# A change to a kernel

A Trainium2 kernel in Tile. Each change is traced through the code before it is run; then its result is given, and at the end why.

## The inputs

From the reference program:

~~~python
D_MODEL = 1024
BATCH = 1
SEQ = 2048
DEPTH = 1
HEAD_DIM = 64
D_MIX = D_MODEL
D_ATTN = D_MIX // 2
D_SGU = D_MIX - D_ATTN
N_ATTN_HEADS = D_ATTN // HEAD_DIM
N_SGU_GROUPS = D_SGU // HEAD_DIM
SGU_GROUP_DIM = D_SGU // N_SGU_GROUPS
D_IN_PROJ = 3 * D_ATTN + 2 * D_SGU
DILATED_BRANCHES = ((128, 1), (512, 4), (2048, 16))
SGU_CHUNK = 128
D_FF = 4 * D_MODEL
N_REL_BUCKETS = 32
REL_MAX_DISTANCE = 1024
RMS_EPS = 1e-6
LN_EPS = 1e-5
NEG_INF = -1e30
kernel_name = "hymba_dilated_attn_gmlp_sandwich"
_drawn_inputs = setup_inputs
def setup_inputs(seed: int = 0) -> dict:
    key = jax.random.key(seed)
    ks = jax.random.split(key, 16)
    f32 = jnp.float32
    def nrm(k, shape, scale):
        return jax.random.normal(k, shape, f32) * scale
    def gain(k, shape):
        return 1.0 + 0.05 * jax.random.normal(k, shape, f32)
    return {
        "x": jax.random.normal(ks[0], (BATCH, SEQ, D_MODEL), f32),
        "g_pre_mix": gain(ks[1], (DEPTH, D_MODEL)),
        "w_in": nrm(ks[2], (DEPTH, D_MODEL, D_IN_PROJ), D_MODEL ** -0.5),
        "sgu_ln_g": gain(ks[3], (DEPTH, D_SGU)),
        "sgu_ln_b": nrm(ks[4], (DEPTH, D_SGU), 0.02),
        "sgu_w": nrm(ks[5], (DEPTH, N_SGU_GROUPS, SGU_CHUNK, SGU_CHUNK), SGU_CHUNK ** -0.5),
        "sgu_b": gain(ks[6], (DEPTH, N_SGU_GROUPS, SGU_CHUNK)),
        "w_out": nrm(ks[7], (DEPTH, D_MIX, D_MODEL), D_MIX ** -0.5),
        "g_post_mix": gain(ks[8], (DEPTH, D_MODEL)),
        "g_pre_ffn": gain(ks[9], (DEPTH, D_MODEL)),
        "w_ff1": nrm(ks[10], (DEPTH, D_MODEL, D_FF), D_MODEL ** -0.5),
        "w_ff2": nrm(ks[11], (DEPTH, D_FF, D_MODEL), D_FF ** -0.5),
        "g_post_ffn": gain(ks[12], (DEPTH, D_MODEL)),
        "rel_bias": nrm(ks[13], (N_REL_BUCKETS, N_ATTN_HEADS), 0.5),
    }
def setup_inputs(seed=0):
    import zlib
    import numpy as np
    out = dict(_drawn_inputs(seed))
    spreads = {}
    factors = {'sgu_ln_b': 5.746}
    for name, (base, spread) in spreads.items():
        noise = np.random.default_rng([zlib.crc32(name.encode()), seed]).standard_normal(out[name].shape)
        drawn = base * np.exp(spread * noise) if base else spread * noise
        out[name] = __import__('jax').numpy.asarray(drawn.astype(out[name].dtype))
    for name, factor in factors.items():
        out[name] = (out[name] * factor).astype(out[name].dtype)
    return out
~~~

## The kernel

This version passes the check below. Parts that the changes do not touch are left out, as marked.

~~~python
import math
from contextlib import ExitStack
import concourse.bass as bass
import concourse.tile as tile
from concourse import mybir
from concourse.masks import make_identity
from concourse._compat import with_exitstack
F32 = mybir.dt.float32
F32R = mybir.dt.float32r
BF16 = mybir.dt.bfloat16
AF = mybir.ActivationFunctionType
ALU = mybir.AluOpType
PSUM = bass.MemoryType.PSUM
DRAM = bass.MemoryType.DRAM
P = 128
S = 2048
D = 1024
NH = 8
DH = 64
FF = 4096
RMS_EPS = 1e-6
LN_EPS = 1e-5
NEG = -1e30
VPAD = 256
DILS = (1, 4, 16)
class Ctx:
    pass
def in_order(tc, start, names):
    last = {}
    for i in tc.nc.cur_bb.bb.instructions[start:]:
        e = str(i.engine).split(".")[-1]
        if e not in names:
            continue
        if e in last:
            tc.add_manual_dep(i, last[e].name,
                              mybir.DependencyInfo(mybir.DependencyClass.NoSync, mybir.DependencyReason.DATA),
                              reason="order")
        last[e] = i
def f32(ap):
    return ap.bitcast(F32)
def split_sbuf(nc, src, hi, lo, scale=None):
    if scale is not None:
        nc.scalar.activation(hi, src, AF.Copy, scale=scale)
        nc.vector.scalar_tensor_tensor(lo, src, scale, f32(hi), ALU.mult, ALU.subtract)
        return
    nc.scalar.copy(hi, src)
    nc.vector.tensor_tensor(lo, src, f32(hi), ALU.subtract)
def piece(nc, c, src, scale=None):
    raw = c.rp.tile([P, 512], F32, name="wraw", tag=c.rtag, bufs=c.nraw)
    nc.sync.dma_start(raw, src)
    wh = c.wp.tile([P, 512], F32R, name="wh", tag="wh")
    wl = c.wp.tile([P, 512], F32R, name="wl", tag="wl")
    split_sbuf(nc, raw, wh, wl, scale)
    return wh, wl
def split_psum(nc, ps, hi, lo, scale=None):
    if scale is None:
        nc.scalar.copy(hi, ps)
        nc.vector.tensor_tensor(lo, ps, f32(hi), ALU.subtract)
    else:
        nc.scalar.activation(hi, ps, AF.Copy, scale=scale)
        nc.vector.scalar_tensor_tensor(lo, ps, scale, f32(hi), ALU.mult, ALU.subtract)
def mm3(nc, out, lh, ll, rh, rl, start=False, stop=False):
    nc.tensor.matmul(out, lhsT=lh, rhs=rl, start=start, stop=False)
    nc.tensor.matmul(out, lhsT=ll, rhs=rh, start=False, stop=False)
    nc.tensor.matmul(out, lhsT=lh, rhs=rh, start=False, stop=stop)
def rstd_pow(nc, out, ms, eps, c):
    nc.gpsimd.tensor_scalar(out, ms, eps, None, ALU.add)
    nc.gpsimd.tensor_tensor(out, out, c.mhalf[:, 0:1], ALU.pow)
def bcast_row(nc, pool, row, n, name, tag=None):
    t = pool.tile([P, n], F32, name=name, tag=tag or name, bufs=1)
    nc.sync.dma_start(t, row.partition_broadcast(P))
    return t
def bias_tables(tc, c, a, oh, pool, psum):
    nc = tc.nc
    rb = pool.tile([33, NH], F32, name="rb", tag="rb", bufs=1)
    nc.gpsimd.memset(rb, 1.0)
    nc.sync.dma_start(rb[0:32, :], a["rel_bias"])
    for br in range(3):
        sl = slice(br * 384, (br + 1) * 384)
        ohs = pool.tile([33, 384], F32, name="ohs", tag="ohs", bufs=1)
        nc.sync.dma_start(ohs, oh[:, sl])
        tabs = pool.tile([NH, 384], F32, name="tabs", tag="tabs", bufs=1)
        t = psum.tile([P, 512], F32, name="tb", tag="tp")
# ... lines 84 to 88 left out
def fload(nc, c, src):
    raw = c.fk.tile([P, 4, P], F32, name="fr", tag="fr", bufs=3)
    nc.sync.dma_start(raw, src)
    return raw
def fsplit(nc, c, raw):
    hi = c.fk.tile([P, 4, P], F32R, name="xh", tag="xh", bufs=2)
    lo = c.fk.tile([P, 4, P], F32R, name="xl", tag="xl", bufs=2)
    nc.gpsimd.tensor_scalar(hi, raw, 1.0, 0.0, ALU.mult, ALU.add)
    nc.gpsimd.tensor_tensor(lo, raw, f32(hi), ALU.subtract)
    return hi, lo
def qk_tiles(c):
    return [c.qk.tile([P, S], F32R, name=n, tag=n) for n in ("qs", "ks")]
def qk_load(nc, c, h, qs, ks, k):
    e, rows = k // 2, slice((k // 2) * DH, (k // 2) * DH + DH)
    r = slice((h % 2) * DH, (h % 2) * DH + DH)
    if k % 2 == 0:
        nc.sync.dma_start(f32(qs[rows]), f32(c.qd[(e + h) % 2][h // 2][r]))
    else:
        nc.sync.dma_start(f32(ks[rows]), f32(c.kd[0][h // 2][r]))
def stage1(tc, c, a, oh):
    nc = tc.nc
    with ExitStack() as ctx:
        hp = ctx.enter_context(tc.tile_pool(name="s1h", bufs=2))
        wk = ctx.enter_context(tc.tile_pool(name="s1k", bufs=2))
        sm = ctx.enter_context(tc.tile_pool(name="s1s", bufs=4))
        pm = ctx.enter_context(tc.tile_pool(name="s1p", bufs=6, space=PSUM))
        pt = ctx.enter_context(tc.tile_pool(name="s1t", bufs=2, space=PSUM))
        c.rp, c.rtag, c.nraw = wk, "wraw", 6
        zctx = ExitStack()
        zp = zctx.enter_context(tc.tile_pool(name="s1z", bufs=2, side="right"))
        x2 = a["x"][0]
        def new_h():
            hh = hp.tile([P, 8, 512], F32R, name="hh", tag="hh")
            hl = hp.tile([P, 8, 512], F32R, name="hl", tag="hl")
            return hh, hl
        def prep(h, blk, i):
            hh, hl = h
            r0 = blk * 512 + i * P
            xt = wk.tile([P, D], F32, name="xt", tag="xt", bufs=4)
            nc.sync.dma_start(xt, x2[r0:r0 + P, :])
            jk = wk.tile([P, D], BF16, name="jk", tag="jk", bufs=1)
            ms = sm.tile([P, 1], F32, name="ms", tag="ms")
            nc.scalar.activation(jk, xt, AF.Square, scale=1.0 / 32.0, accum_out=ms)
            rs = sm.tile([P, 1], F32, name="rs", tag="rs")
            rstd_pow(nc, rs, ms, RMS_EPS, c)
            if blk < 2:
                nc.vector.tensor_scalar(xt, xt, rs, None, ALU.mult)
            else:
                nc.scalar.activation(xt, xt, AF.Copy, scale=rs)
            ht = wk.tile([P, 8, P], F32, name="ht", tag="ht")
            ts = slice(i * P, (i + 1) * P)
            for j in range(2):
                t = pt.tile([P, 512], F32, name="tp", tag="tp")
                for k in range(4):
                    kc = 4 * j + k
                    nc.tensor.transpose(t[:, k * P:(k + 1) * P], xt[:, kc * P:(kc + 1) * P], c.ident)
                split_psum(nc, t.rearrange("p (k t) -> p k t", k=4), hh[:, 4 * j:4 * j + 4, ts], hl[:, 4 * j:4 * j + 4, ts])
            nc.gpsimd.tensor_tensor(ht, f32(hh[:, :, ts]), f32(hl[:, :, ts]), ALU.add)
            nc.scalar.dma_start(c.hd[4 * blk + i], ht)
        def prep_all(blk):
            h = new_h()
            for i in range(4):
                prep(h, blk, i)
            return h
        win = a["w_in"][0]
        def wpiece(col0, kc):
            return piece(nc, c, win[kc * P:(kc + 1) * P, col0:col0 + 512], scale=c.gmix[:, kc:kc + 1])
        def wload(col0):
            return [wpiece(col0, kc) for kc in range(8)]
        def banks():
            return [pm.tile([P, 512], F32, name=f"mm{i}", tag="mm") for i in range(4)]
        def chan_major(ws, h):
            hh, hl = h
            bs = banks()
            for kc in range(8):
                wh, wl = ws[kc]
                for m in range(4):
                    cs = slice(m * P, (m + 1) * P)
                    mm3(nc, bs[m], wh[:, cs], wl[:, cs], hh[:, kc, :], hl[:, kc, :], kc == 0, kc == 7)
            return bs
        def tok_major(ws, h, by_tile=False):
            hh, hl = h
            bs = banks()
            order = [(kc, m) for kc in range(8) for m in range(4)]
            if by_tile:
                order.sort(key=lambda x: x[1])
            for kc, m in order:
                ts = slice(m * P, (m + 1) * P)
                mm3(nc, bs[m], hh[:, kc, ts], hl[:, kc, ts], *ws[kc], kc == 0, kc == 7)
            return bs
        def do_v(ws, h, blk, by_tile=False):
            for m, b in enumerate(tok_major(ws, h, by_tile)):
                vt = wk.tile([P, NH, 2 * DH], F32R, name="vt", tag="vt", bufs=3)
                bv = b.rearrange("p (h d) -> p h d", h=NH)
                split_psum(nc, bv, vt[:, :, 0:DH], vt[:, :, DH:])
                r0 = blk * 512 + m * P
                nc.sync.dma_start(f32(c.vd[VPAD + r0:VPAD + r0 + P]), f32(vt))
        def do_qk(ws, h, blk, dst, scale):
            for m, b in enumerate(chan_major(ws, h)):
                e2 = wk.tile([P, 2, 512], F32R, name="e2", tag="vt", bufs=3)
# ... lines 189 to 200 left out
        def do_zv(ws, h):
            vh = zp.tile([P, 4, 512], F32R, name="vh", tag="vh")
            vl = zp.tile([P, 4, 512], F32R, name="vl", tag="vl")
            for m, b in enumerate(tok_major(ws, h)):
                z = zp.tile([P, 512], F32, name="z", tag="z")
                nc.scalar.activation(z, b, AF.Gelu_apprx_tanh)
                st = sm.tile([P, nc.vector.BN_STATS_DIM], F32, name="st", tag="st")
                nc.vector.bn_stats(st, z)
                mv = sm.tile([P, nc.vector.BN_AGGR_DIM], F32, name="mv", tag="mv")
                nc.vector.bn_aggr(mv, st)
                rs = sm.tile([P, 1], F32, name="rs2", tag="rs2")
# ... lines 212 to 217 left out
        def do_sgu(v, blk):
            vh, vl = v
            u = zp.tile([P, 4, 512], F32, name="u", tag="u", bufs=1)
            for j in range(4):
                ps = pm.tile([P, 512], F32, name="sg", tag="mm")
# ... lines 223 to 234 left out
        wsh = zp.tile([P, 8, P], F32R, name="wsh", tag="wsh", bufs=1)
        wsl = zp.tile([P, 8, P], F32R, name="wsl", tag="wsl", bufs=1)
        bT = zp.tile([P, 8], F32, name="bT", tag="bT", bufs=1)
        def consts():
            wr = wk.tile([P, 8, P], F32, name="wr", tag="xt", bufs=4)
            nc.sync.dma_start(wr, a["sgu_w"][0].rearrange("g t s -> t g s"))
            for j in range(2):
                t = pt.tile([P, 512], F32, name="tpw", tag="tp")
# ... lines 243 to 246 left out
            br = wk.tile([8, P], F32, name="br", tag="br", bufs=1)
            nc.sync.dma_start(br, a["sgu_b"][0])
            t = pt.tile([P, 512], F32, name="tpb", tag="tp")
            nc.tensor.transpose(t[:, 0:8], br, c.ident[0:8, 0:8])
            nc.vector.tensor_copy(bT, t[:, 0:8])
        def gates(ws, hs, b0, w_next, between=None):
            v = do_zv(ws, hs[0])
            if between:
                between()
            w = wload(w_next)
            v2 = do_zv(ws, hs[1])
            do_sgu(v, b0)
            do_qk(w, hs[0], b0, c.qd, 0.125)
            do_sgu(v2, b0 + 1)
            return w
# ... lines 262 to 275 left out
        zeros = wk.tile([P, NH, 2 * DH], F32, name="zeros", tag="vt", bufs=3)
# ... lines 277 to 297 left out
        c.qk = c.fctx.enter_context(tc.tile_pool(name="s2q", bufs=2, side="right"))
        c.fk = c.fctx.enter_context(tc.tile_pool(name="s2fk", bufs=2, side="right"))
        c.unit = [c.hd[i, :, 4 * hf:4 * hf + 4, :] for i in range(16) for hf in range(2)]
# ... lines 301 to 306 left out
def stage2(tc, c, a):
    nc = tc.nc
    LEAD = 2
    with ExitStack() as ctx:
        cst = ctx.enter_context(tc.tile_pool(name="s2c", bufs=1))
        vp = ctx.enter_context(tc.tile_pool(name="s2v", bufs=2))
        pp = ctx.enter_context(tc.tile_pool(name="s2p", bufs=25))
        tp = ctx.enter_context(tc.tile_pool(name="s2t", bufs=2))
        wk = ctx.enter_context(tc.tile_pool(name="s2k", bufs=2))
        sm = ctx.enter_context(tc.tile_pool(name="s2s", bufs=2))
        ctx.enter_context(c.fctx)
        fk = c.fk
        c.rp, c.rtag, c.nraw = fk, "fr", 3
        ps_s = ctx.enter_context(tc.tile_pool(name="s2ps", bufs=2, space=PSUM))
        ps_t = ctx.enter_context(tc.tile_pool(name="s2pt", bufs=3, space=PSUM))
        ps_o = ctx.enter_context(tc.tile_pool(name="s2po", bufs=1, space=PSUM))
        ps_f = ctx.enter_context(tc.tile_pool(name="s2pf", bufs=2, space=PSUM))
        dr = ctx.enter_context(tc.tile_pool(name="s2d", bufs=2, space=DRAM))
# ... lines 325 to 327 left out
        def loadb(o, br):
            off, n = (127, 256) if br < 2 else (191, 128)
            t = o.b[br] = wk.tile([P, n], F32, name=f"bias{br}", tag=f"bias{br}", bufs=1)
            ap = c.bt[o.h, 0:1, br * 384 + off:br * 384 + off + n]
            nc.sync.dma_start(t, bass.AP(ap.tensor, ap.offset, [[3 * 384, P], [1, n]]))
        def paced(f, *args):
            ins = nc.cur_bb.bb.instructions
            at = len(ins)
            r = f(*args)
            pe = next((i for i in reversed(ins[:at]) if str(i.engine).split(".")[-1] == "PE"), None)
            if pe is not None:
                for i in ins[at:]:
                    if "DMA" in type(i).__name__:
                        tc.add_manual_dep(i, pe.name,
                                          mybir.DependencyInfo(mybir.DependencyClass.Sync, mybir.DependencyReason.DATA),
                                          reason="pace")
            return r
        def load(h):
            o = Head()
            m, r = h // 2, slice((h % 2) * DH, (h % 2) * DH + DH)
            o.h = h
            o.qs, o.ks = (c.qs, c.ks) if h == 0 else qk_tiles(c)
            o.kl = cst.tile([P, S], F32R, name="kl", tag="kl", bufs=2)
            o.nm = sm.tile([P, 3, 16], F32, name="nm", tag="nm")
            o.dn = sm.tile([P, 3, 16], F32, name="dn", tag="dn")
            o.p, o.s, o.t, o.v, o.b, o.qg = {}, {}, {}, {}, {}, {}
            def part(k):
                if k < 4:
                    qk_load(nc, c, h, o.qs, o.ks, k)
                else:
                    for rows in (slice(0, DH), slice(DH, P)):
                        nc.sync.dma_start(f32(o.kl[rows]), f32(c.kd[1][m][r]))
            o.part = part
            return o
        def loadv(o, br):
            vh = c.vd[:, o.h, :]
            v = vp.tile([P, 20, P], F32R, name="v", tag="v")
# ... lines 365 to 367 left out
            elif br == 1:
                v = o.v[br] = v.rearrange("p (r c) d -> p r c d", r=4)
                v4 = vh.rearrange("(l r) d -> l r d", r=4)
                for k in range(5):
                    nc.sync.dma_start(f32(v[:, :, k, :]), f32(v4[P * k:P * k + P]))
            else:
                o.v[br] = v[:, 0:16, :]
                nc.sync.dma_start(f32(v[:, 0:16, :]), f32(vh[VPAD:VPAD + S].rearrange("(p r) d -> p r d", r=16)))
        def regroup(o, g):
            t = o.qg[g] = cst.tile([P, 4, P], F32R, name="qg", tag="qg", bufs=2)
            n = 16 if g < 4 else 4
            q = f32(o.qs).rearrange("p (l r) -> p r l", r=n)
            src = q[:, 4 * g:4 * g + 4, :] if g < 4 else q[:, g - 4, :].rearrange("p (j l) -> p j l", j=4)
            nc.gpsimd.tensor_copy(t, src)
        def queries(o, br, i):
            if br == 0:
                return o.qs[:, i * P:(i + 1) * P]
            return o.qg[4 * (2 - br) + i // 4][:, i % 4, :]
        def keys(t, br, i, lo, hi):
            v = t.rearrange("p (r l) -> p r l", r=4)
            if br == 0:
                return v[:, :, lo // 4:hi // 4]
            if br == 1:
                return v[:, i // 4, lo:hi]
            return v[:, i % 4].rearrange("p (l a) -> p a l", a=4)[:, i // 4, :]
        def col(br, i):
            return i if br != 1 else (i % 4) * 4 + i // 4
        def window(br, i):
            if br == 2:
                return 0, P, 0
            nb = 16 if br == 0 else 4
            j = i % nb
            lo, hi = (64 if j == 0 else 0), (192 if j == nb - 1 else 256)
            return lo, hi, P * j - 64
        def blocks(g, w2):
            br, k = 2 - g // 4, g % 4
            if br < 2:
                return [(br, 4 * k + 2 * w2 + e, 256 * e, 256) for e in range(2)]
            return [(br, 4 * k + e, P * e, P) for e in range(4)]
        def halves(g):
            return 2 if g >= 4 else 1
        def scores(o, g, w2):
            ps = ps_s.tile([P, 512], F32, name="s", tag="s")
            todo = []
            for br, i, at, wd in blocks(g, w2):
                lo, hi, base = window(br, i)
                so = ps[:, at + lo:at + hi]
                out = so.rearrange("p (r l) -> p r l", r=4) if br == 0 else so
                ql = queries(o, br, i)
                nc.tensor.matmul(out, lhsT=ql, rhs=keys(o.kl, br, i, base + lo, base + hi), start=True, stop=False)
                nc.tensor.matmul(out, lhsT=ql, rhs=keys(o.ks, br, i, base + lo, base + hi), start=False, stop=True)
                todo.append((br, i, at, lo, hi, so))
            o.s[g, w2] = todo
        def maxima(o, g, w2):
            p = o.p[g, w2] = pp.tile([P, 512], F32, name="p", tag="p")
            for br, i, at, lo, hi, so in o.s.pop((g, w2)):
                cc = col(br, i)
                if lo:
# ... lines 426 to 429 left out
                if br == 0:
                    so = so.rearrange("p (r l) -> p l r", r=4)
                    po, bo = (x.rearrange("p (l r) -> p l r", r=4) for x in (po, bo))
                nc.vector.tensor_tensor_reduce(po, so, bo, -1.0, 1e38, ALU.add, ALU.min, o.nm[:, br, cc:cc + 1])
        def to_positions(src, y, tag, q=(nc.sync, nc.sync)):
            t = ps_s.tile([P, 512], F32, name="tx", tag="s")
            st = sm.tile([16, P], F32, name="st" + tag, tag="st")
            x2 = dr.tile([S], F32, name="x2" + tag, tag="x2" + tag)
            nc.sync.dma_start(x2.rearrange("(j p r) -> p j r", j=4, r=4),
                              src[:, 1, :].rearrange("p (j r) -> p j r", r=4))
            nc.tensor.transpose(t[0:16, 0:P], src[:, 0, :], c.ident)
            nc.vector.tensor_copy(st, t[0:16, 0:P])
            x1 = dr.tile([S], F32, name="x1" + tag, tag="x1" + tag)
            q[0].dma_start(x1.rearrange("(t p) -> t p", p=P), st)
            q[1].dma_start(y[:, 1, :], x2.rearrange("(p c) -> p c", c=16))
            q[1].dma_start(y[:, 0, :], x1.rearrange("(p c) -> p c", c=16))
        def exchange(o):
            y = sm.tile([P, 2, 16], F32, name="y", tag="y")
            to_positions(o.nm, y, "a")
            yield
            o.m = sm.tile([P, 3, 16], F32, name="m", tag="m")
            mm = o.m[:, 2, :]
            nc.vector.tensor_tensor(mm, y[:, 0, :], y[:, 1, :], ALU.min)
            nc.vector.tensor_tensor(mm, mm, o.nm[:, 2, :], ALU.min)
            zt = sm.tile([16, P], F32, name="zt", tag="zt")
            z = dr.tile([S], F32, name="z", tag="z")
            nc.sync.dma_start(z.rearrange("(p c) -> p c", c=16), mm)
            nc.sync.dma_start(o.m[:, 1, :].rearrange("p (j r) -> p j r", r=4),
                              z.rearrange("(j p r) -> p j r", j=4, r=4))
            nc.sync.dma_start(zt, z.rearrange("(t p) -> t p", p=P))
            yield
            t = ps_s.tile([P, 512], F32, name="tz", tag="s")
            nc.tensor.transpose(t[:, 0:16], zt, c.ident[0:16, 0:16])
            nc.vector.tensor_copy(o.m[:, 0, :], t[:, 0:16])
        def denominators(o):
            y = sm.tile([P, 2, 16], F32, name="yd", tag="yd")
            last = o.h == NH - 1
            to_positions(o.dn, y, "b", (nc.scalar, nc.sync) if last else (nc.sync, nc.sync))
            yield
            d = sm.tile([P, 16], F32, name="d", tag="d")
            nc.vector.tensor_tensor(d, y[:, 0, :], y[:, 1, :], ALU.add)
            nc.vector.tensor_tensor(d, d, o.dn[:, 2, :], ALU.add)
            nc.vector.reciprocal(d, d)
            nc.sync.dma_start(c.rd[o.h].rearrange("(p c) -> p c", c=16), d)
        def exps(o, g, w2):
            p = o.p[g, w2]
            for br, i, at, wd in blocks(g, w2):
                lo, hi, _ = window(br, i)
                cc = col(br, i)
                nc.scalar.activation(p[:, at + lo:at + hi], p[:, at + lo:at + hi], AF.Exp, bias=o.m[:, br, cc:cc + 1],
                                     scale=-1.0, accum_out=o.dn[:, br, cc:cc + 1])
        def transposes(o, g, w2):
            p = o.p.pop((g, w2))
            if w2 == 0:
                n = 512 * halves(g)
                o.t[g] = [tp.tile([P, n], F32R, name=x, tag=x) for x in ("th", "tl")]
            ps = ps_t.tile([P, 512], F32, name="t", tag="t")
            for w in range(4):
                sl = slice(w * P, (w + 1) * P)
                nc.tensor.transpose(ps[:, sl], p[:, sl], c.ident)
            o.s[g, w2, "t"] = ps
        def upper(o, g, w2):
            nc.scalar.copy(o.t[g][0][:, 512 * w2:512 * w2 + 512], o.s[g, w2, "t"])
        def lower(o, g, w2):
            th, tl = (x[:, 512 * w2:512 * w2 + 512] for x in o.t[g])
            nc.vector.tensor_tensor(tl, o.s.pop((g, w2, "t")), f32(th), ALU.subtract)
        def values(o, g):
            br, k = 2 - g // 4, g % 4
            if g == 0:
                o.acc = wk.tile([P, S], F32, name="acc", tag="acc", bufs=1)
            th, tl = o.t.pop(g)
            ops = o.s[g, "o"] = ps_o.tile([P, 512], F32, name="o", tag="o")
            if br < 2:
                v = o.v[br]
                todo = []
                for ch in (1, 3, 2, 0, 4):
                    vc = v[:, 4 * k + ch, :] if br == 0 else v[:, k, ch, :]
                    todo.append((vc, slice(max(0, 256 * ch - P), min(1024, 256 * ch + P)),
                                 slice(max(0, P * (ch - 1)), min(512, P * (ch + 1)))))
            else:
                todo = [(o.v[br][:, 4 * k + w, :], slice(w * P, (w + 1) * P), slice(w * P, (w + 1) * P))
                        for w in range(4)]
            for z, (vc, sl, so) in enumerate(todo):
                nc.tensor.matmul(ops[:, so], lhsT=vc, rhs=tl[:, sl], start=z == 0, stop=False)
                nc.tensor.matmul(ops[:, so], lhsT=vc, rhs=th[:, sl], start=False, stop=z == len(todo) - 1)
        def gather(o, g):
            br, k = 2 - g // 4, g % 4
            ops = o.s.pop((g, "o"))
            if br == 2:
                av = o.acc.rearrange("p (l r) -> p r l", r=16)[:, 4 * k:4 * k + 4, :]
                nc.scalar.copy(av, ops.rearrange("p (r l) -> p r l", r=4))
            elif br == 1:
                av = o.acc.rearrange("p (l r) -> p r l", r=4)[:, k, :]
                nc.vector.tensor_tensor(av, ops, av, ALU.add)
            else:
                sl = slice(512 * k, 512 * k + 512)
                av = o.acc[:, sl] if k < 3 else wk.tile([P, 512], F32, name="av", tag="av", bufs=1)
                nc.vector.tensor_tensor(av, ops, o.acc[:, sl], ALU.add)
                lo = wk.tile([DH, 512], F32, name="lo", tag="lo", bufs=1)
                nc.sync.dma_start(lo, av[DH:P])
                later(2 * step + 3, combine(o, av, lo, sl), ())
        def combine(o, av, lo, sl):
            nc.gpsimd.tensor_tensor(lo, lo, av[0:DH], ALU.add)
            nc.gpsimd.dma_start(c.od[o.h * DH:(o.h + 1) * DH, sl], lo)
            return
            yield
        def out_piece(row, n):
            return piece(nc, c, a["w_out"][0][row:row + P, n * 512:(n + 1) * 512])
        def gate():
            ws, c.wo = c.wu, []
            units, nxt, raw = c.unit + [c.sgd[0], c.sgd[1]], c.xs, c.raw
            def tail(i, u, s):
                nc.scalar.activation(u, u, AF.Tanh, scale=math.sqrt(2.0 / math.pi))
                nc.vector.scalar_tensor_tensor(u, u, 1.0, s, ALU.add, ALU.mult)
                yield 0
                t = ps_f.tile([P, 512], F32, name="ft", tag="f")
                for j in range(4):
                    nc.tensor.transpose(t[:, j * P:(j + 1) * P], u[:, j * P:(j + 1) * P], c.ident)
                yield 4 * 107
                g = fk.tile([P, 512], F32, name="g", tag="fs", bufs=1)
                nc.scalar.copy(g, t)
                nc.sync.dma_start(c.sgd[i], g.rearrange("p (j t) -> p j t", j=4))
            todo, ws2 = [], []
            TA, TB, FS = 2, 5, 1
            for i in range(16):
                ps = ps_f.tile([P, 512], F32, name="f", tag="f")
                for hf in range(2):
                    xh, xl = nxt
                    for k in range(4):
# ... lines 559 to 566 left out
                        if kc == TA and todo:
                            rest = tail(*todo.pop())
                            next(rest)
                        if kc == TB:
                            if i > 0:
                                yield from rest
                            s = fk.tile([P, 512], F32, name="fs", tag="fs", bufs=1)
                            nc.sync.dma_start(s, c.sd[i])
                u = fk.tile([P, 512], F32, name="fu", tag="fu", bufs=1)
                nc.scalar.activation(u, ps, AF.Square, scale=math.sqrt(0.044715))
                nc.vector.scalar_tensor_tensor(u, u, 1.0, ps, ALU.add, ALU.mult)
                nc.vector.scalar_tensor_tensor(s, ps, 0.5, s, ALU.mult, ALU.mult)
                yield 0
                todo.append((i, u, s))
            for i in range(16):
                xh, xl = nxt
                for n in range(2):
                    ps = ps_f.tile([P, 512], F32, name="f2", tag="f")
                    for k in range(4):
                        mm3(nc, ps, xh[:, k, :], xl[:, k, :], *ws2[4 * n + k], k == 0, k == 3)
                        if n == 0 and k == TA and todo:
                            rest = tail(*todo.pop())
                            next(rest)
                        if i == 0 and n == 1 and k == 1:
                            yield from rest
                        if n == 0 and k == FS and raw is not None:
                            nxt = fsplit(nc, c, raw)
                            raw = fload(nc, c, c.sgd[i + 2]) if i + 2 < 16 else None
                        if i == 15:
                            c.wo.append(out_piece(k * P, n))
                        yield 3 * 213
                    ot = fk.tile([P, 512], F32, name="ot", tag=("fs", "fu")[n], bufs=1)
                    nc.scalar.copy(ot, ps)
                    nc.sync.dma_start(c.part[i * P:(i + 1) * P, n * 512:(n + 1) * 512], ot)
        NG = 12
        STEPS = NH * NG + NG + LEAD + 2
        heads = {}
        fill = gate()
        PRE, POST = 8 * 1000.0, 4 * 1000.0
        FT = 16 * (24 * 213 + 4 * 107) + 16 * 24 * 213
        done = [0.0]
        def filler(upto):
            while done[0] < upto * FT:
                t = next(fill, None)
                if t is None:
                    return
                done[0] += t
        jobs = {}
        def later(at, gen, gaps):
            k = 0
            parts = gen
            def run():
                nonlocal k
                if next(parts, 0) is None:
                    k += 1
                    jobs.setdefault(at + sum(gaps[:k]), []).append(run)
            jobs.setdefault(at, []).append(run)
        FR = (0.35, 0.6, 0.85, 1.0)
# ... lines 625 to 628 left out
        cost = [0.0] * STEPS
        for s_ in range(NH * NG):
            g = s_ % NG
            cost[s_] += 860
            cost[s_ + NG + LEAD + 1] += 436 * halves(g)
            cost[s_ + NG + LEAD + 2] += 1080 if g >= 4 else 860
        lo_, hi_ = 0.0, 20000.0
        for _ in range(50):
            mid = (lo_ + hi_) / 2
            lo_, hi_ = (mid, hi_) if sum(max(0.0, mid - x) for x in cost) < FT - PRE - POST else (lo_, mid)
        plan = [PRE]
        for x in cost:
            plan.append(plan[-1] + max(0.0, lo_ - x))
        XG, ZG, DG, LQ = 3, 6, 5, 3
        VL = 0
        filler(PRE / FT)
        for step in range(STEPS):
            sa, sb, st, sv = step, step - NG - LEAD, step - NG - LEAD - 1, step - NG - LEAD - 2
            ga = gb = gt = gv = -1
            if sa < NH * NG:
                ha, ga = divmod(sa, NG)
                if ha + 1 < NH:
                    if ga == LQ:
                        heads[ha + 1] = load(ha + 1)
                    if LQ <= ga < LQ + 5:
                        paced(heads[ha + 1].part, ga - LQ)
                nb = {1: (ha, 1), 4: (ha, 0), 9: (ha + 1, 2)}.get(ga)
                if nb and nb[0] < NH:
                    paced(loadb, heads[nb[0]], nb[1])
                hn, gn = divmod(sa + 1, NG)
                if hn < NH and gn < 8:
                    regroup(heads[hn], gn)
            for br in range(3):
                x = sb - 4 * (2 - br) + VL
                if x >= 0 and x % NG == 0 and x // NG < NH:
                    paced(loadv, heads[x // NG], br)
            if 0 <= sb < NH * NG:
                hb, gb = divmod(sb, NG)
            if 0 <= st < NH * NG:
                ht, gt = divmod(st, NG)
            if 0 <= sv < NH * NG:
                hv, gv = divmod(sv, NG)
            frac = lambda q: (plan[step] + q * (plan[step + 1] - plan[step])) / FT
            A = lambda f, w2: ga >= 0 and w2 < halves(ga) and f(heads[ha], ga, w2)
            B = lambda f, w2: gb >= 0 and w2 < halves(gb) and f(heads[hb], gb, w2)
            T = lambda f, w2: gt >= 0 and w2 < halves(gt) and f(heads[ht], gt, w2)
# ... lines 675 to 685 left out
            if gb == NG - 1:
                later(2 * step + (2 if hb == NH - 1 else 4), denominators(heads[hb]), (DG,))
            T(lower, 0)
            for run in jobs.pop(2 * step, []):
                run()
            T(transposes, 1)
# ... lines 692 to 696 left out
            if ga == NG - 1:
                later(2 * step + 2, exchange(heads[ha]), (XG, ZG))
            for run in jobs.pop(2 * step + 1, []):
                run()
            filler(frac(FR[3]))
        while jobs:
            for run in jobs.pop(min(jobs)):
                run()
        for _ in fill:
            pass
        in_order(tc, start, ("PE", "Activation"))
def stage3(tc, c, a, out):
# ... lines 709 to 712 left out
    with ExitStack() as ctx:
        cst = ctx.enter_context(tc.tile_pool(name="s3c", bufs=1))
        hp = ctx.enter_context(tc.tile_pool(name="s3h", bufs=1))
        wk = ctx.enter_context(tc.tile_pool(name="s3k", bufs=2))
        sm = ctx.enter_context(tc.tile_pool(name="s3s", bufs=4))
        pm = ctx.enter_context(tc.tile_pool(name="s3p", bufs=6, space=PSUM))
        pt = ctx.enter_context(tc.tile_pool(name="s3t", bufs=2, space=PSUM))
        dr = ctx.enter_context(tc.tile_pool(name="s3d", bufs=1, space=DRAM))
        c.rp, c.rtag, c.nraw = wk, "wraw", 4
        x1d = [dr.tile([1024, D], F32, name=f"x1d{e}", tag=f"x1d{e}") for e in range(2)]
        def meansq(src):
            jk = wk.tile([P, D], BF16, name="jk3", tag="jk3", bufs=1)
            ms = sm.tile([P, 1], F32, name="ms3", tag="ms3")
            nc.scalar.activation(jk, src, AF.Square, scale=1.0 / 32.0, accum_out=ms)
            rs = sm.tile([P, 1], F32, name="rs3", tag="rs3")
            rstd_pow(nc, rs, ms, RMS_EPS, c)
            return rs
        def prep(x1, hh, hl, i):
            normed(x1)
            turned(x1, hh, hl, i)
        def normed(x1):
            rs = meansq(x1)
            nc.scalar.activation(x1, x1, AF.Copy, scale=rs)
        def turned(x1, hh, hl, i):
            for j in range(2):
                t = pt.tile([P, 512], F32, name="tp3", tag="tp3")
                for k in range(4):
                    kc = 4 * j + k
                    nc.tensor.transpose(t[:, k * P:(k + 1) * P], x1[:, kc * P:(kc + 1) * P], c.ident)
                split_psum(nc, t.rearrange("p (k t) -> p k t", k=4), hh[:, 4 * j:4 * j + 4, i * P:(i + 1) * P],
                           hl[:, 4 * j:4 * j + 4, i * P:(i + 1) * P])
        def new_h():
            hh = hp.tile([P, 8, 1024], F32R, name="hh3", tag="hh3")
            hl = hp.tile([P, 8, 1024], F32R, name="hl3", tag="hl3")
            return hh, hl
        h = new_h()
        fpa = ctx.enter_context(tc.tile_pool(name="s3f", bufs=2))
        def ff1_unit(h, ws, c0, es, fs, pool):
            hh, hl = h
            bs = [pm.tile([P, 512], F32, name=f"f{m}", tag="mm3") for m in range(2 * len(es))]
            for kc in range(8):
                wh, wl = ws[kc]
                for m, b in enumerate(bs):
                    k, e = divmod(m, len(es))
                    cs = slice(c0 + k * P, c0 + (k + 1) * P)
                    ts = slice(es[e] * 512, (es[e] + 1) * 512)
                    mm3(nc, b, wh[:, cs], wl[:, cs], hh[:, kc, ts], hl[:, kc, ts], kc == 0, kc == 7)
                yield
            for k in range(2):
                if len(fs) == k:
                    fs.append(tuple(pool.tile([P, 1024], F32R, name=x, tag=x) for x in ("fh", "fl")))
                fh, fl = fs[k]
                for e in range(len(es)):
                    ts = slice(es[e] * 512, (es[e] + 1) * 512)
                    sq = wk.tile([P, 512], F32, name="sq", tag="sq")
                    nc.scalar.activation(sq, bs[k * len(es) + e], AF.Relu)
                    nc.gpsimd.tensor_tensor(sq, sq, sq, ALU.mult)
                    split_sbuf(nc, sq, fh[:, ts], fl[:, ts])
        def load2(g):
            return [[piece(nc, c, w2[(4 * g + k) * P:(4 * g + k + 1) * P, n * 512:(n + 1) * 512]) for k in range(4)]
                    for n in range(2)]
        with ExitStack() as octx:
            op = octx.enter_context(tc.tile_pool(name="s3o", bufs=8, side="right"))
            rctx = octx.enter_context(ExitStack())
            om = rctx.enter_context(tc.tile_pool(name="s3m", bufs=3, side="right"))
            orp = rctx.enter_context(tc.tile_pool(name="s3r", bufs=4, side="right"))
            gmix = bcast_row(nc, cst, a["g_post_mix"][0:1], D, "gmix", "gain")
            def first(kc, pr):
                raw = wk.tile([P, 512], F32, name="wraw", tag="wraw", bufs=c.nraw)[:, 0:256]
                nc.sync.dma_start(raw, w1[kc * P:(kc + 1) * P, pr * 256:(pr + 1) * 256])
                wh = op.tile([P, 256], F32R, name="w1h", tag="w1h")
                wl = op.tile([P, 256], F32R, name="w1l", tag="w1l")
                split_sbuf(nc, raw, wh, wl, c.gffn[:, kc:kc + 1])
                return wh, wl
            def operand(i):
                sl = slice(i * P, (i + 1) * P)
                fa = om.tile([P, 4, P], F32, name="fa", tag="fa")
                fr = om.tile([P, 4, P], F32, name="fr", tag="fr")
                nc.sync.dma_start(fa, c.od[:, sl].rearrange("(k p) s -> p k s", p=P))
                rv = c.rd[:, sl].rearrange("(k e) s -> e k s", e=2)
                for e in range(2):
                    nc.sync.dma_start(fr[e * DH:(e + 1) * DH], rv[e].partition_broadcast(DH))
                mh = om.tile([P, 4, P], F32R, name="mh", tag="mh")
                ml = om.tile([P, 4, P], F32R, name="ml", tag="ml")
                nc.gpsimd.tensor_tensor(fa, fa, fr, ALU.mult)
                split_sbuf(nc, fa, mh, ml)
                return mh, ml
            def rest(i):
                r = orp.tile([P, D], F32, name="r", tag="r")
                nc.sync.dma_start(r, c.part[i * P:(i + 1) * P, :])
                xt = wk.tile([P, D], F32, name="xt3", tag="xt3", bufs=3)
                nc.sync.dma_start(xt, x2[i * P:(i + 1) * P, :])
                return r, xt
            def post(i, r, xt):
                rs = meansq(r)
                nc.vector.scalar_tensor_tensor(r, r, rs, gmix, ALU.mult, ALU.mult)
                nc.vector.tensor_tensor(r, r, xt, ALU.add)
                nc.scalar.dma_start(x1d[i // 8][(i % 8) * P:(i % 8 + 1) * P, :], r)
            ahead, near, behind = 2, 2, 1
            ops = [operand(i) for i in range(ahead)]
            rx = [rest(i) for i in range(near)]
            old, wa, wb, fs0 = [], [], [], []
            for i in range(16):
                if i + ahead < 16:
                    ops.append(operand(i + ahead))
                if i + near < 16:
                    rx.append(rest(i + near))
                if 1 <= i < 5:
                    wa += [first(kc, 0) for kc in range(2 * i - 2, 2 * i)]
                (mh, ml), (r, xt) = ops.pop(0), rx.pop(0)
                if i in (5, 9):
                    unit = ff1_unit(h, wa, 0, (i // 9,), fs0, fpa)
                steps = {5: 3, 6: 3, 7: 3, 9: 2, 10: 2, 11: 2, 12: 3}.get(i, 0)
                for n in range(2):
                    b = pm.tile([P, 512], F32, name="mo", tag="mm3")
                    ns = slice(n * 512, (n + 1) * 512)
                    for kc in range(4):
                        mm3(nc, b, mh[:, kc, :], ml[:, kc, :], *c.wo[4 * n + kc], kc == 0, kc == 3)
                    nc.vector.tensor_tensor(r[:, ns], b, r[:, ns], ALU.add)
                    for _ in range((steps + 1 - n) // 2):
                        next(unit, None)
                post(i, r, xt)
                if len(old) == behind:
                    prep(*old.pop(0))
                if i < 8:
                    old.append((r, h[0], h[1], i))
                if i >= 13:
                    wb += [first(kc, 1) for kc in range(len(wb), (3, 6, 8)[i - 13])]
            rctx.close()
            v0 = load2(0)
            fpb = ctx.enter_context(tc.tile_pool(name="s3g", bufs=2))
            fs1 = []
            for _ in ff1_unit(h, wb, 0, (0, 1), fs1, fpb):
                pass
        gpost = bcast_row(nc, cst, a["g_post_ffn"][0:1], D, "gpost", "gain")
        with ExitStack() as fctx:
            ap_ = fctx.enter_context(tc.tile_pool(name="s3a", bufs=1, side="right"))
            def load1(g):
                return [piece(nc, c, w1[kc * P:(kc + 1) * P, g * 512:(g + 1) * 512], scale=c.gffn[:, kc:kc + 1])
                        for kc in range(8)]
            def ff1(h, ws):
                fs = []
                for pr, pool in enumerate((fpa, fpb)):
                    two = []
                    for _ in ff1_unit(h, ws, 2 * pr * P, (0, 1), two, pool):
                        pass
                    fs += two
                return fs
            def ff2(fs, ws, acc, first, last, done):
                groups = [[(n, 4 * q + m) for m in range(4)] for n in range(2) for q in range(2)]
                if last:
                    groups = [[(n, m) for m in range(2) for n in range(2)]] + [[(n, m) for n in range(2)] for m in range(2, 8)]
                for grp in groups:
                    bs = [pm.tile([P, 512], F32, name=f"g{m}", tag="mm3") for m in range(len(grp))]
                    order = [(k, e) for k in range(4) for e in range(len(grp))]
                    if len(grp) == 2:
                        order.sort(key=lambda x: x[1])
                    for k, e in order:
                        n, m = grp[e]
                        fh, fl = fs[k]
                        ts = slice(m * P, (m + 1) * P)
                        mm3(nc, bs[e], fh[:, ts], fl[:, ts], *ws[n][k], k == 0, k == 3)
                    if last:
                        for e in range(0, len(grp), 2):
                            done(grp[e][1], bs[e:e + 2])
                        continue
                    for b, (n, m) in zip(bs, grp):
                        av = acc[:, m, n * 512:(n + 1) * 512]
                        if first:
                            nc.scalar.copy(av, b)
                        else:
                            nc.vector.tensor_tensor(av, b, av, ALU.add)
            NG = FF // 512
            ws = None
            for half in range(2):
                acc = ap_.tile([P, 8, D], F32, name="acc3", tag="acc3")
                def done(i, bs):
                    x1 = wk.tile([P, D], F32, name="xf", tag="xt3", bufs=3)
                    rows = slice(i * P, (i + 1) * P)
                    nc.sync.dma_start(x1, x1d[half][rows, :])
                    jk = wk.tile([P, D], BF16, name="jk3", tag="jk3", bufs=1)
                    ms = sm.tile([P, 2], F32, name="ms4", tag="ms4")
                    y = ap_.tile([P, D], F32, name="y", tag="y", bufs=1)
                    for n, b in enumerate(bs):
                        ns = slice(n * 512, (n + 1) * 512)
                        av = acc[:, i, ns]
                        nc.vector.tensor_tensor(av, b, av, ALU.add)
                        nc.scalar.activation(jk[:, ns], av, AF.Square, scale=1.0 / 32.0, accum_out=ms[:, n:n + 1])
                        nc.vector.tensor_tensor(y[:, ns], av, gpost[:, ns], ALU.mult)
                    rs = sm.tile([P, 1], F32, name="rs4", tag="rs4")
                    nc.gpsimd.tensor_scalar(rs, ms[:, 0:1], ms[:, 1:2], RMS_EPS, ALU.add, ALU.add)
                    nc.gpsimd.tensor_tensor(rs, rs, c.mhalf[:, 0:1], ALU.pow)
                    for n in range(2):
                        ns = slice(n * 512, (n + 1) * 512)
                        nc.vector.scalar_tensor_tensor(x1[:, ns], y[:, ns], rs, x1[:, ns], ALU.mult, ALU.add)
                        nc.sync.dma_start(out2[half * 1024 + i * P:half * 1024 + (i + 1) * P, ns], x1[:, ns])
                    if half == 0 and i < 7:
                        turned(nx.pop(0), hn[0], hn[1], i + 1)
                        if i + 3 < 8:
                            nx.append(next_in(i + 3))
                def next_in(i):
                    x1 = ap_.tile([P, D], F32, name="xp", tag="xp", bufs=2)
                    nc.sync.dma_start(x1, x1d[1][i * P:(i + 1) * P, :])
                    normed(x1)
                    return x1
                hn = None
                for g in range(NG):
                    v, fs = (v0, fs0 + fs1) if half == g == 0 else (load2(g), ff1(h, ws))
                    last = g == NG - 1
                    if not last or half == 0:
                        ws = load1((g + 1) % NG)
                    if last and half == 0:
                        hn = new_h()
                        turned(next_in(0), hn[0], hn[1], 0)
                        nx = [next_in(1), next_in(2)]
                    ff2(fs, v, acc, g == 0, last, done)
                h = hn
def onehot():
# ... lines 931 to 943 left out
def scratch(c, mk):
    c.vd = mk("vd", [S + 2 * VPAD, NH, 2 * DH])
    c.qd = [[mk(f"qd{e}{m}", [P, S]) for m in range(4)] for e in range(2)]
    c.kd = [[mk(f"kd{e}{m}", [P, S]) for m in range(4)] for e in range(2)]
    c.hd = mk("hd", [16, P, 8, P], F32)
    c.sd = mk("sd", [16, P, 512], F32)
    c.sgd = mk("sgd", [16, P, 4, P], F32)
    c.part = mk("part", [S, D], F32)
    c.tab = mk("tab", [NH, 3 * 384], F32)
    c.bt = mk("bt", [NH, P, 3 * 384 + 1], F32)
    c.od = mk("od", [512, S], F32)
    c.rd = mk("rd", [NH, S], F32)
def common(ctx, tc, c):
    nc = tc.nc
    cp = ctx.enter_context(tc.tile_pool(name="common", bufs=1))
    c.cp = cp
    c.ident = cp.tile([P, P], F32, name="ident", tag="ident")
    make_identity(nc, c.ident)
    c.mhalf = cp.tile([P, 48], F32, name="mhalf", tag="mhalf")
    nc.gpsimd.memset(c.mhalf, -0.5)
def gains(nc, c, a):
    g = c.cp.tile([P, 2, 8], F32, name="gain", tag="gain")
    c.gmix, c.gffn = g[:, 0, :], g[:, 1, :]
    for v, n in ((c.gmix, "g_pre_mix"), (c.gffn, "g_pre_ffn")):
        nc.sync.dma_start(v, a[n][0].rearrange("(k p) -> p k", p=P))
@with_exitstack
def hymba_kernel(ctx, tc, a, oh, out):
    c = Ctx()
    common(ctx, tc, c)
    dp = ctx.enter_context(tc.tile_pool(name="scratch", bufs=1, space=DRAM))
    scratch(c, lambda n, s, dt=F32R: dp.tile(s, dt, name=n, tag=n))
    c.wp = ctx.enter_context(tc.tile_pool(name="weights", bufs=8))
    c.fctx = ExitStack()
    gains(tc.nc, c, a)
    stage1(tc, c, a, oh)
    stage2(tc, c, a)
    stage3(tc, c, a, out)
_INS = ["x", "g_pre_mix", "w_in", "sgu_ln_g", "sgu_ln_b", "sgu_w", "sgu_b", "w_out", "g_post_mix",
        "g_pre_ffn", "w_ff1", "w_ff2", "g_post_ffn", "rel_bias"]
_OUTS = [((1, S, D), "float32")]
def kernel(**inputs):
# ... lines 985 to 991 left out
    for name in _INS:
        arr = _np.ascontiguousarray(inputs[name])
        arrays[f"in_{name}_dram"] = arr
        args[name] = nc.dram_tensor(f"in_{name}_dram", arr.shape, _mybir.dt.from_np(arr.dtype),
                                    kind="ExternalInput").ap()
    arrays["in_onehot_dram"] = onehot()
    oh = nc.dram_tensor("in_onehot_dram", (33, 3 * 384), F32, kind="ExternalInput").ap()
    outs = []
    for i, (shape, dtype) in enumerate(_OUTS):
        dt = _mybir.dt.from_np(_np.dtype(dtype))
        outs.append(nc.dram_tensor(f"out_{i}_dram", shape, dt, kind="ExternalOutput").ap())
# ... lines 1003 to 1008 left out
~~~

## The check

Each version is built for the chip and then run in the instruction-level simulator with its race detector on. The run must end, and the outputs must be finite and agree with the reference within bounds. A version can fail by a data race, a semaphore race, a deadlock, NaN or inf, wrong values, a read of memory that it has not written, or a refusal by the build. The simulator fills memory that was never written with NaN and refuses most reads of bytes that still belong to an earlier tile. Tile gives a tile its slot at its first write; tiles of one tag take their slots in the order in which the code first writes them, while other ready work may be reordered; a deadlock over slots is found when the kernel is built.

## Change 1, to the kernel above

~~~diff
--- before.py
+++ after.py
@@ -451,7 +451,7 @@
             mm = o.m[:, 2, :]
             nc.vector.tensor_tensor(mm, y[:, 0, :], y[:, 1, :], ALU.min)
             nc.vector.tensor_tensor(mm, mm, o.nm[:, 2, :], ALU.min)
-            zt = sm.tile([16, P], F32, name="zt", tag="zt")
+            zt = sm.tile([16, P], F32, name="zt", tag="st")
             z = dr.tile([S], F32, name="z", tag="z")
             nc.sync.dma_start(z.rearrange("(p c) -> p c", c=16), mm)
             nc.sync.dma_start(o.m[:, 1, :].rearrange("p (j r) -> p j r", r=4),
@@ -462,7 +462,7 @@
             nc.tensor.transpose(t[:, 0:16], zt, c.ident[0:16, 0:16])
             nc.vector.tensor_copy(o.m[:, 0, :], t[:, 0:16])
         def denominators(o):
-            y = sm.tile([P, 2, 16], F32, name="yd", tag="yd")
+            y = sm.tile([P, 2, 16], F32, name="yd", tag="y")
             last = o.h == NH - 1
             to_positions(o.dn, y, "b", (nc.scalar, nc.sync) if last else (nc.sync, nc.sync))
             yield
@@ -523,14 +523,12 @@
                 nc.vector.tensor_tensor(av, ops, av, ALU.add)
             else:
                 sl = slice(512 * k, 512 * k + 512)
-                av = o.acc[:, sl] if k < 3 else wk.tile([P, 512], F32, name="av", tag="av", bufs=1)
+                av = o.acc[:, sl] if k < 2 else wk.tile([P, 512], F32, name="av", tag="av", bufs=2)
                 nc.vector.tensor_tensor(av, ops, o.acc[:, sl], ALU.add)
-                lo = wk.tile([DH, 512], F32, name="lo", tag="lo", bufs=1)
-                nc.sync.dma_start(lo, av[DH:P])
-                later(2 * step + 3, combine(o, av, lo, sl), ())
-        def combine(o, av, lo, sl):
-            nc.gpsimd.tensor_tensor(lo, lo, av[0:DH], ALU.add)
-            nc.gpsimd.dma_start(c.od[o.h * DH:(o.h + 1) * DH, sl], lo)
+                nc.sync.dma_start(c.od[o.h * DH:(o.h + 1) * DH, sl], av[0:DH])
+                later(2 * step + (3 if o.h < NH - 1 else 2), combine(o, av, sl), ())
+        def combine(o, av, sl):
+            nc.gpsimd.dma_start(c.od[o.h * DH:(o.h + 1) * DH, sl], av[DH:P], accum_op=ALU.add)
             return
             yield
         def out_piece(row, n):
@@ -546,7 +544,7 @@
                 for j in range(4):
                     nc.tensor.transpose(t[:, j * P:(j + 1) * P], u[:, j * P:(j + 1) * P], c.ident)
                 yield 4 * 107
-                g = fk.tile([P, 512], F32, name="g", tag="fs", bufs=1)
+                g = fk.tile([P, 512], F32, name="g", tag="g", bufs=1)
                 nc.scalar.copy(g, t)
                 nc.sync.dma_start(c.sgd[i], g.rearrange("p (j t) -> p j t", j=4))
             todo, ws2 = [], []
@@ -602,7 +600,7 @@
         STEPS = NH * NG + NG + LEAD + 2
         heads = {}
         fill = gate()
-        PRE, POST = 8 * 1000.0, 4 * 1000.0
+        PRE, POST = 8 * 1000.0, 14 * 1000.0
         FT = 16 * (24 * 213 + 4 * 107) + 16 * 24 * 213
         done = [0.0]
         def filler(upto):
@@ -727,9 +725,6 @@
             rs = sm.tile([P, 1], F32, name="rs3", tag="rs3")
             rstd_pow(nc, rs, ms, RMS_EPS, c)
             return rs
-        def prep(x1, hh, hl, i):
-            normed(x1)
-            turned(x1, hh, hl, i)
         def normed(x1):
             rs = meansq(x1)
             nc.scalar.activation(x1, x1, AF.Copy, scale=rs)
@@ -775,7 +770,7 @@
             op = octx.enter_context(tc.tile_pool(name="s3o", bufs=8, side="right"))
             rctx = octx.enter_context(ExitStack())
             om = rctx.enter_context(tc.tile_pool(name="s3m", bufs=3, side="right"))
-            orp = rctx.enter_context(tc.tile_pool(name="s3r", bufs=4, side="right"))
+            orp = rctx.enter_context(tc.tile_pool(name="s3r", bufs=5, side="right"))
             gmix = bcast_row(nc, cst, a["g_post_mix"][0:1], D, "gmix", "gain")
             def first(kc, pr):
                 raw = wk.tile([P, 512], F32, name="wraw", tag="wraw", bufs=c.nraw)[:, 0:256]
@@ -808,7 +803,7 @@
                 nc.vector.scalar_tensor_tensor(r, r, rs, gmix, ALU.mult, ALU.mult)
                 nc.vector.tensor_tensor(r, r, xt, ALU.add)
                 nc.scalar.dma_start(x1d[i // 8][(i % 8) * P:(i % 8 + 1) * P, :], r)
-            ahead, near, behind = 2, 2, 1
+            ahead, near, behind = 2, 2, 2
             ops = [operand(i) for i in range(ahead)]
             rx = [rest(i) for i in range(near)]
             old, wa, wb, fs0 = [], [], [], []
@@ -820,9 +815,9 @@
                 if 1 <= i < 5:
                     wa += [first(kc, 0) for kc in range(2 * i - 2, 2 * i)]
                 (mh, ml), (r, xt) = ops.pop(0), rx.pop(0)
-                if i in (5, 9):
-                    unit = ff1_unit(h, wa, 0, (i // 9,), fs0, fpa)
-                steps = {5: 3, 6: 3, 7: 3, 9: 2, 10: 2, 11: 2, 12: 3}.get(i, 0)
+                if i in (6, 10):
+                    unit = ff1_unit(h, wa, 0, (i // 10,), fs0, fpa)
+                steps = {6: 3, 7: 3, 8: 2, 9: 1, 10: 3, 11: 3, 12: 3}.get(i, 0)
                 for n in range(2):
                     b = pm.tile([P, 512], F32, name="mo", tag="mm3")
                     ns = slice(n * 512, (n + 1) * 512)
@@ -831,13 +826,15 @@
                     nc.vector.tensor_tensor(r[:, ns], b, r[:, ns], ALU.add)
                     for _ in range((steps + 1 - n) // 2):
                         next(unit, None)
+                if len(old) == behind:
+                    turned(*old.pop(0))
+                if 0 < i <= 8:
+                    normed(old[-1][0])
                 post(i, r, xt)
-                if len(old) == behind:
-                    prep(*old.pop(0))
                 if i < 8:
                     old.append((r, h[0], h[1], i))
                 if i >= 13:
-                    wb += [first(kc, 1) for kc in range(len(wb), (3, 6, 8)[i - 13])]
+                    wb += [first(kc, 1) for kc in range(len(wb), (2, 5, 8)[i - 13])]
             rctx.close()
             v0 = load2(0)
             fpb = ctx.enter_context(tc.tile_pool(name="s3g", bufs=2))
~~~

### Trace

1. Hunks in diff order.
 - `zt` moves to tag "st" of pool `sm` (2 slots, [16,128] fp32), shared with `st`.
 - `yd` moves to tag "y" of `sm` (2 slots, [128,2,16]), shared with `y`.
 - `gather`: `av` is a view of `o.acc` for k < 2, else a `wk` tile with bufs=2. `lo` goes. A sync DMA writes `av[0:DH]` to `c.od`; `combine` becomes a gpsimd accumulating DMA of `av[DH:P]` to the same rows, with job time +3 or +2.
 - `g` in `gate` takes its own tag "g", bufs=1, in `fk`.
 - `POST` becomes 14000.
 - `prep` is removed.
 - `orp` goes from 4 to 5 slots of [128,1024].
 - `behind` goes from 1 to 2.
 - The ff1 units start at i = 6 and 10, with a new `steps` table.
 - `turned` and `normed` are called separately, before `post`.
 - The `wb` counts become (2, 5, 8).

2. Tag "st". Per head the writes run in the order st ("a"), zt, st ("b"). Can two slots lock? `st` is read only by the `x1` DMA, traced in the same call. `zt` is read by the transpose after `yield`, 6 half-steps later. The exchange and denominators jobs do interleave across heads, but each `st` frees itself without needing a later tile of the tag, and a `zt` waits only on its own transpose. No cycle appears.

3. Tag "y". `y` is filled in `to_positions` and read after 3 half-steps; `yd` is read after 5. The exchange jobs start 2 half-steps after ga = 11. The denominators start 4 after gb = 11, which lies LEAD = 2 steps plus a head later. At most two are live, and each reader depends on nothing newer in the tag. Shapes match.

4. `gather`. At g = 8 and 9 (k = 0, 1) `av` is in `acc`; at g = 10 and 11 it is a tile. Does the next head's first write to `acc` (bufs=1) precede a pending read? The k = 1 combine is queued at 2*step+3, the second half of g = 10's step. The next head's g = 0 gather comes at step+3, after it in trace. `av` for k = 2 and 3 takes two slots, and both are drained before the next head's k = 2. For head 7 the job at 2*step+2 either runs in the next step or in `while jobs`, so none is lost.

5. The accumulate. Is it legal and ordered? The Trainium skill's DMA page allows accumulation only when issued from GpSimd, which holds here. It also warns that an accumulating DMA beside another access of the same bytes loses updates unless the earlier semaphore is awaited. `c.od` is a tile of the "scratch" DRAM pool, so the plain write and the accumulate overlap as tracked accesses and a wait is generated. Both sides are fp32 [64,512] and each element is named once. Stage 3 reads `c.od` as a tracked read after it. The old value of `lo + av` equals the new sum.

6. Stage 2 space in bytes.
 - common 768, weights 32768, cst 20480, vp 20480, pp 51200, tp 16384
 - wk: 1024 + 1024 + 512 + 8192 + 4096 = 14848
 - sm: 2 × (192+192+512+128+192+64) = 2560
 - qk 32768; fk: 6144 + 8192 + 2048 × 3 = 20480

 The total is 212736 against about 208 KiB. The printed tags fit with about 100 bytes over; lines of stage 2 that are left out could add tags, so this rests on the printed ones.

7. Tag "g" against "fs". `s` is now alone in "fs" in the first half of `gate`, and `ot` uses "fs" and "fu" later. `g` has one slot, freed by its DMA to `c.sgd[i]`. Removing a sharer cannot create a slot cycle.

8. `POST` alters only the pacing plan; `for _ in fill` drains the rest of the filler.

9. Stage 3 space: 768 + 32768 + 4096 (gain) + 65536 (hp) + 26624 (wk) + about 512 (sm) + 16384 (fpa) + 16384 (op) + 24576 (om) + 20480 (orp) = 208128, which leaves about 4,700. It fits.

10. Slots of `r`. Trip i allocates r(i+2), while r(i+1), r(i), r(i-1) and r(i-2) live: five. r(i-3) was last read by `turned` in trip i-1, already traced. No lock.

11. `normed` before `post`: `normed(old[-1][0])` scales r(i-1), whose `post` ran in trip i-1, so its x1d DMA read precedes the in-place scale and is tracked. Order is sound.

12. Units. `steps` for i = 6..9 sums 3+3+2+1 = 9 calls: 8 yields and the evacuation. For i = 10..12 it is 3+3+3 = 9. The first unit reads tokens 0..511, tiles 0..3; the second reads 512..1023, tiles 4..7. The `wb` pieces start at i = 13, after `wa` was last read, and reach 8.

13. Are tiles 0..7 all turned before use? Contents of `old` by hand:
 - i = 0: empty, nothing is turned, append 0.
 - i = 1: [0], length 1, no turn; normed 0; append 1.
 - i = 2: [0,1], `len(old) == behind`, turned 0; normed 1; append 2.
 - i = 5: [3,4], turned 3, so the first unit at i = 6 has tiles 0..3.
 - i = 7: [5,6], turned 5; normed 6; append 7.
 - i = 8: [6,7], turned 6, leaving [7]; normed 7; `if i < 8` is false, so no append.
 - i = 9: [7], length 1, and `len(old) == behind` is 1 == 2, false.
 - i = 10..15: the same, and nothing drains `old` after the loop.

 In the passing code behind = 1, so i = 8 popped tile 7. Now `turned` never runs for it.

14. Consequence. `turned(r7, ...)` was the only writer of `hh[:, :, 896:1024]` and `hl` there. At i = 10 `ff1_unit(h, wa, 0, (1,), ...)` feeds `hh[:, kc, 512:1024]` to `mm3`, as do the later half 0 units. `hn = new_h()` comes only at the end of half 0. Those columns were never written in this tile; pool `hp` opens after the stage 2 pools closed, so the bytes are either an earlier tile's or fresh NaN. The read itself is refused before any value reaches an output.

15. Weighing. The unwritten last tile of `h` is certain on every schedule and is met in the second ff1 unit. The accumulate closes by tracked dependencies, and the space sums fit on printed lines. The forecast is a read of memory never written or still owned by an earlier tile.

Verdict before the run: it reads memory that it has not written, or goes out of bounds (chance of passing: 3 in 100).

### Result

The version read memory that it had not written, or went out of bounds.

~~~text
RuntimeError: Attempt to read data for sbuf tensor hl3_9950 (id: 1309) accessed memory that's potentially conflicting with
  - v_8692 (line 364, id: 1168)
~~~

## Trying a fix

Steps 13 and 14 found it. `hl3_9950` (id 1309) is the tile read, as `rl` in `mm3`'s first matmul; `v_8692` (line 364, id 1168) is stage 2's earlier owner of the bytes. The turn condition must also release tile 7 at i = 9, before the unit at i = 10.

~~~diff
--- before.py
+++ after.py
@@ -827,5 +827,5 @@
                     for _ in range((steps + 1 - n) // 2):
                         next(unit, None)
-                if len(old) == behind:
+                if old and i >= behind:
                     turned(*old.pop(0))
                 if 0 < i <= 8:
~~~

Trips 2 to 9 now turn tiles 0 to 7, and `old` is empty from trip 10, so both halves of `h` are complete before their units. At trip 9 `r` tiles 7 to 11 fill the five slots, as in steady state, and tile 7 was scaled at trip 8. The space total is unchanged. What remains is a fault in later code that the refused read hid. Chance of passing: 92 in 100.

The patched version passed the check.

The run confirms that the printed check accepts the change once tile 7 is turned at i = 9; the patched version was not run on a chip. The patch cures the fault: it supplies the missing write, on which the second unit's reads now depend, and keeps all of the change except the turn condition. The accumulate into `c.od`, the shared tags and the space sums passed only together with the rest, so none is proven alone.

## Why change 1 failed

The rule that decides is that every byte a matmul reads must first be written in its own tile. It comes from the check, and the missing write comes from the code. Before the change, `behind` = 1 kept one item queued, so the test on `len(old)` still matched one trip after the last append. A chip would be harmed too (not run): the feed-forward input of tokens 896 to 1023 would be leftover data.

The trace in hindsight. The forecast was right. Step 13 decided it by running `old` by hand, and step 14 carried it to the read; both hold. Step 3 says that the denominators start 4 half-steps after gb = 11; for head 7 the code has 2 (`2 if hb == NH - 1 else 4`), which changes nothing here.

Recounted and matching: 212736 bytes in stage 2 (printed tags), 208128 in stage 3 with about 4,700 left, nine calls per unit, five live `r` tiles. Step 14 left open whether the bytes were an earlier tile's or NaN; the message settles it as an earlier tile's.

The pass of the patched version, which keeps every other edit, settles for the check, and only in combination, the doubts about space, shared tags "st" and "y", the two `av` slots and the accumulate into `c.od`. The space sum of step 6 rested on printed tags, with lines of stage 2 left out.

To carry over. When a software-pipelined loop is given a deeper lag through a queue popped on an exact length, run the queue past the last append and check that each queued item is popped before its first reader.
